# A change to a kernel

A Trainium2 kernel in raw Bass. Each change is traced through the code before it is run; then its result is given, and at the end why.

## The inputs

From the reference program:

~~~python
D_MODEL = 1024
BATCH = 1
SEQ = 512
DEPTH = 1
N_META = 16
POOL_WIDTH = D_MODEL // 2
POOL_WINDOWS = (2, 4, 8, 16)
POOL_GROUP = POOL_WIDTH // len(POOL_WINDOWS)
N_HEADS = 8
HEAD_DIM = 64
ATTN_WIDTH = N_HEADS * HEAD_DIM
Q_BLOCK = 128
RMS_EPS = 1e-6
IN_SIZES = (POOL_WIDTH, POOL_WIDTH, ATTN_WIDTH, ATTN_WIDTH, ATTN_WIDTH, ATTN_WIDTH, N_HEADS, D_MODEL, D_MODEL)
N_IN = 2 * POOL_WIDTH + 4 * ATTN_WIDTH + N_HEADS + 2 * D_MODEL
N_HEADS_2 = D_MODEL // HEAD_DIM
N_SB_HEADS = N_HEADS_2 // 2
N_CA_HEADS = N_HEADS_2 - N_SB_HEADS
D_SB = N_SB_HEADS * HEAD_DIM
D_CA = N_CA_HEADS * HEAD_DIM
D_IN = 3 * D_SB + 3 * D_CA
D_FF = 4 * D_MODEL
CHUNK = 64
LEFT_CHUNKS = 8
BAND = (LEFT_CHUNKS + 1) * CHUNK
REL_CLIP = 128
N_REL = 2 * REL_CLIP + 1
EPS = 1e-6
NEG_INF = -1e30
_drawn_inputs = setup_inputs
def setup_inputs(seed=0):
    out = dict(first_inputs(seed))
    for name, value in second_inputs(seed + 1).items():
        if name != "x":
            out[name + "_2"] = value
    return out
def setup_inputs(seed=0):
    import zlib
    import numpy as np
    out = dict(_drawn_inputs(seed))
    spreads = {}
    factors = {'meta_tokens': 3.465,
     'norm_g': 6.23,
     'final_norm_g': 2.872,
     'g_norm1_2': 8.0,
     'g_q_2': 8.0,
     'g_k_2': 8.0,
     'rel_bias_2': 8.0,
     'g_norm2_2': 8.0,
     'b_ada_2': 3.408}
    for name, (base, spread) in spreads.items():
        noise = np.random.default_rng([zlib.crc32(name.encode()), seed]).standard_normal(out[name].shape)
        drawn = base * np.exp(spread * noise) if base else spread * noise
        out[name] = __import__('jax').numpy.asarray(drawn.astype(out[name].dtype))
    for name, factor in factors.items():
        out[name] = (out[name] * factor).astype(out[name].dtype)
    return out
~~~

## The kernel

This version passes the check below. Parts that the changes do not touch are left out, as marked.

~~~python
from contextlib import ExitStack
import concourse.bass as bass
from concourse import mybir
F32 = mybir.dt.float32
F32R = mybir.dt.float32r
ALU = mybir.AluOpType
ACT = mybir.ActivationFunctionType
AX = mybir.AxisListType
D = 1024
SEQ = 512
META = 16
TOK = META + SEQ
UNIT = 2048
RATE_CA, RATE_SB, RATE_WO = 1.5, 2, 2.5
NEG = -1.0e30
EPS = 1e-6
# ... lines 17 to 19 left out
    ada = [("ada", "w_ada_2", kt, g) for g in range(3) for kt in range(8)]
    out = [("rows", "w_in", kh, C_V) for kh in range(2)]
    out += [("cols", "w_in", C_ZA + 256 * j, C_ZA + 256 * j + 128) for j in range(2)]
    for kind, p in ORDER_1:
# ... lines 24 to 52 left out
class Sig:
    def __init__(self, sem, step):
        self.sem, self.step, self.n = sem, step, 0
    def now(self):
        return (self, self.n)
class Lane:
    def __init__(self):
        self.ops, self.seen = [], {}
    def __call__(self, method, *args, w=(), s=None, **kw):
        need = {}
        stack = [w]
# ... lines 64 to 77 left out
    def run(self, eng):
        for need, method, args, kw, s in self.ops:
            for sig, v in need:
                eng.wait_ge(sig.sem, v)
            ins = method(*args, **kw)
            if s is not None:
# ... lines 84 to 97 stand in the diff
    A, V, G, T, SY = nc.scalar, nc.vector, nc.gpsimd, nc.tensor, nc.sync
    with ExitStack() as ctx:
        def sb(name, shape, dt=F32, where=ctx):
            return where.enter_context(nc.sbuf_tensor(name, shape, dt))
        sigs = {}
        def S(name, step=1):
            if name not in sigs:
                sigs[name] = Sig(ctx.enter_context(nc.semaphore("s_" + name)), step)
            return sigs[name]
        def DS(name):
            return S(name, 16)
        pe, act, dve, pool, sp = Lane(), Lane(), Lane(), Lane(), Lane()
        psum = ctx.enter_context(nc.psum_tensor("psum", [128, 8, 512], F32))
        banks = [Bank(psum[:, i, :]) for i in range(8)]
        NR, NH = 3, 2
        raw = sb("raw", [128, NR, UNIT])
        wh = sb("wh", [128, NH, UNIT], F32R)
        wl = sb("wl", [128, NH, UNIT], F32R)
        hh = sb("hh", [128, 8, TOK], F32R)
        hl = sb("hl", [128, 8, TOK], F32R)
        ah = sb("ah", [128, 8, SEQ], F32R)
# ... lines 119 to 132 stand in the diff
        ccol = sb("ccol", [128, 4, 8])
# ... lines 134 to 150 stand in the diff
        landed, slot_free, parts_of, done, ada = {}, {}, {}, {}, {"free": None}
        def load():
            n = st["dma"]
            if n < len(units):
                st["dma"] += 1
# ... lines 156 to 163 left out
            def piece(i):
                def run():
                    c = slice(512 * i, 512 * i + 512)
                    ada["t"][i] = dve(V.scalar_tensor_tensor, acc[:, c], raw[:, n % NR, c], cact[:, kt:kt + 1],
                                      acc[:, c], ALU.mult, ALU.add, w=[landed[n], ada["t"][i], t_cact],
                                      s=S("v_acc"))
                    if i == 3:
                        slot_free[n] = ada["t"][3]
                        load()
                        if kt == 7:
                            ada["ready"] = (g, ada["t"][3])
                return run
# ... lines 176 to 178 left out
        def split_next():
# ... lines 180 to 182 left out
            n = st["split"]
            if n >= len(units):
                return
            st["split"] += 1
            w = st["w"]
# ... lines 188 to 206 stand in the diff
                return
            ring = st["ring"]
            g, tk = ada.pop("ready")
            ends = []
            for hf in range(2):
# ... lines 212 to 221 left out
                else:
# ... lines 223 to 228 left out
                    src = b.ap[:, 0:16].rearrange("p (a b) -> p a b", b=2)[:, :, 0]
                    if which in (0, 3):
                        t2 = dve(V.tensor_copy, cols[:, j, :], src, w=t, s=S("v_ada"))
                    else:
                        t2 = dve(V.scalar_tensor_tensor, cols[:, j, :], src, 1.0, c_g1 if which == 1 else c_g2,
                                 ALU.add, ALU.mult, w=[t, t_small], s=S("v_ada"))
                    b.free = [t2]
# ... lines 236 to 242 stand in the diff
        def fill(n):
            st["due"] += n
            while st["due"] >= 1:
                st["due"] -= 1
                if queue:
                    queue.pop(0)()
# ... lines 249 to 266 stand in the diff
                    self.left -= 1
                if self.left == 4:
                    ada_finish()
            def over(self, t):
                done[self.w] = t
                pump(1)
        def three(bank, lh, ll, rh, rl, first, last, w=None, s=None):
            pe(T.matmul, bank, lh, rh, start=first, stop=False, skip_group_check=True, w=w)
            pe(T.matmul, bank, lh, rl, start=False, stop=False, skip_group_check=True)
            return pe(T.matmul, bank, ll, rh, start=False, stop=last, skip_group_check=True, s=s)
        def group_cols(u, bank, src, src_tok, sub=0, base=None, nk=8, c0=0, n=SEQ, k0=0):
            for k in range(nk):
                o = (k * 256 + sub * 128) if base is None else base + 128 * k
                t = three(bank.ap[:, 0:n], u.h[:, o:o + 128], u.l[:, o:o + 128], src[0][:, k0 + k, c0:c0 + n],
                          src[1][:, k0 + k, c0:c0 + n], k == 0, k == nk - 1,
                          w=[src_tok[k0 + k], u.t[o // 512], bank.free if k == 0 else None],
                          s=S("t_mm") if k == nk - 1 else None)
                if n == SEQ:
                    if k % 2:
                        u.slot()
                    fill(st["rate"])
            return t
        def group_rows(src, src_tok, tiles, bank_of, evac, khs=(0, 1), before=None, mid=None):
# ... lines 290 to 313 left out
        def split_sb(hi, lo, src, w):
            t1 = act(A.activation, hi, src, ACT.Copy, w=w, s=S("a_hi"))
            return [t1, dve(V.tensor_tensor, lo, src, hi.bitcast(F32), ALU.subtract, w=[t1, w], s=S("v_lo"))]
        def rstd(w, i, n, inv, rows=128):
            v = sm[0:rows, i:i + n]
            t = pool(G.tensor_scalar, v, v, inv, EPS, ALU.mult, ALU.add, w=w, s=S("p_ms"))
            return pool(G.tensor_tensor, v, v, half[0:rows, 0:n], ALU.pow, w=[t, t_const], s=S("p_rstd"))
        def square_sum(src, i, w, rows=128):
# ... lines 322 to 324 left out
        def transposed(tiles, ring, take):
            toks = {}
            def one(kt):
                b = ring.next()
                for i, (src, tk) in enumerate(tiles):
                    t = pe(T.transpose, b.ap[:, 128 * i:128 * i + 128], src[:, 128 * kt:128 * kt + 128],
                           ident[:, :], w=[tk, t_const, b.free if i == 0 else None],
                           s=S("t_tp") if i == len(tiles) - 1 else None)
                toks[kt] = take(kt, b, t)
            def ahead(kt):
                while len(toks) < min(8, kt + 4):
                    one(len(toks))
            return toks, ahead
        first = ExitStack()
        xt = sb("xt", [128, 4, D], where=first)
        xm = sb("xm", [META, D], where=first)
        wfb = sb("wfb", [128, 8, 128], where=first)
        wfh = sb("wfh", [128, 8, 128], F32R, where=first)
# ... lines 343 to 354 stand in the diff
            r = rstd(t, 310 + i, 1, 1.0 / D, rows)
            t2 = dve(V.tensor_scalar, src, src, sm[0:rows, 310 + i:311 + i], None, ALU.mult, w=r, s=S("v_xn"))
            normed.append((src, t2))
        bm = banks[4]
# ... lines 359 to 368 left out
        bm.free = [t1, t_hm]
        def take_first(kt, b, t):
            g, o = c_ng[:, kt:kt + 1], hh[:, kt, META:TOK]
            t1 = act(A.activation, o, b.ap, ACT.Copy, scale=g, w=t, s=S("a_hi"))
            t2 = dve(V.scalar_tensor_tensor, hl[:, kt, META:TOK], b.ap, g, o.bitcast(F32), ALU.mult,
# ... lines 374 to 380 stand in the diff
        class Att:
            def __init__(self, kind, m, v2, p_sb, pt, tring, oring, sring, ybase, after=None):
                self.kind, self.m, self.v2, self.p, self.pt = kind, m, v2, p_sb, pt
                self.tring, self.oring, self.sring, self.ybase = tring, oring, sring, ybase
# ... lines 385 to 393 left out
                self.prepare, self.begun = None, set()
            def score(self, h, i):
                m, kind, n = self.m, self.kind, 128 * (i + 1)
                if i == 3 and h < 7 and self.prepare:
# ... lines 398 to 421 stand in the diff
                old = self.tok.get(4 * h + i - 16)
# ... lines 423 to 470 stand in the diff
                i0, rows, w = max(j, 0), (128 if j >= 0 else META), 512 - 128 * max(j, 0)
                for i in range(i0, 4):
                    o = self.off[i] + (self.m + 128 * j if j >= 0 else 0)
# ... lines 474 to 546 stand in the diff
                        queue.append(scores.pop(0))
            queue.extend(scores)
            if att:
                last_head.append((att, h))
# ... lines 551 to 569 left out
        ub, us, pw = mis[:, 0:528], (mis[:, 528:1056], mis[:, 1056:1584]), mis[:, 1584:2096]
        za = gt.rearrange("p a b -> p (a b)").rearrange("p (a b) -> p a b", a=4)
# ... lines 572 to 574 left out
        b1 = ExitStack()
        v2 = sb("v2", [128, 5, 8, 128], F32R, where=b1)
        p_sb = sb("p_sb", [128, 2, 4 * META + 1280], where=b1)
# ... lines 578 to 588 stand in the diff
            fg.extra[h] = (cb[:, i, :], sp(SY.dma_start, cb[:, i, :], crows[h:h + 1, :].to_broadcast([128, TOK]),
                                           w=[t_crow, first_over, fg.used.get(h - 2)], s=DS(f"d_cb{i}")))
# ... lines 591 to 597 stand in the diff
                t = three(b.ap[:, 0:n], wfh[:, k, :], wfl[:, k, :], hh[:, k, c0:c0 + n], hl[:, k, c0:c0 + n],
                          k == 0, k == 7, w=[tw, h_tok[k], b.free], s=S("t_mm") if k == 7 else None)
        dve(V.tensor_scalar, fa[:, 0:META], fmb.ap[:, 0:META], c_bf, None, ALU.add, w=[t, t_small], s=S("v_f"))
        ta = dve(V.tensor_scalar, fa[:, META:TOK], fb.ap, c_bf, None, ALU.add, w=t, s=S("v_f"))
        fb.free, fmb.free = [ta], [ta]
# ... lines 603 to 611 left out
        fg.pfree = first_over
# ... lines 613 to 626 left out
        for j in range(2):
            u = Unit()
            for sub in range(2):
                b = pr.next()
                t = group_cols(u, b, hs, h_tok, sub, c0=META)
                fg.za[2 * j + sub] = (za[:, 2 * j + sub, :], gate(za[:, 2 * j + sub, :], b, t, None))
# ... lines 633 to 643 stand in the diff
            i = p % 2
            u = Unit()
            scored(fg, p - 2)
            old = [fg.pair_over.get(p - 2), first_over]
            b = pr.next()
# ... lines 649 to 673 stand in the diff
                tt = dve(V.tensor_tensor, dst[:, lo:TOK], src[:, lo:TOK], src[:, lo - dd:TOK - dd], ALU.add,
                         w=tt, s=S("v_u"))
                src = dst
            pd = us[(p + 1) % 2][:, META:TOK]
            tt = dve(V.scalar_tensor_tensor, pd, src[:, META:TOK], 1.0 / (2 << p), ub[:, META:TOK], ALU.mult,
# ... lines 679 to 695 left out
        used = {"us": None, "ub": None}
        for kind, p in ORDER_1:
# ... lines 698 to 708 left out
        for e_ in range(4):
# ... lines 710 to 719 left out
            if e_ == 0:
# ... lines 721 to 728 left out
                gf = sb("gf", [128, D], where=w1)
                w1a = ExitStack()
                mh = sb("mh", [128, 8, SEQ], F32R, where=w1a)
                ml = sb("ml", [128, 8, SEQ], F32R, where=w1a)
# ... lines 733 to 739 stand in the diff
                b = pr.next()
                t = group_cols(u, b, (ah, al), at_tok, base=dd * 1024, nk=4)
                t1 = dve(V.tensor_tensor, mt[:, 0, :], b.ap, sg[:, 2 * dd, :], ALU.mult,
# ... lines 743 to 753 left out
        at_free[0] = t
        t1s, normed, chains, t_kept, m_over = {}, {}, [], [], []
# ... lines 756 to 776 left out
        def evac_out(ch):
            def evac(i, b, t):
# ... lines 779 to 781 left out
                if ch:
                    tick()
                    chains.append(both_norms(i))
# ... lines 785 to 791 stand in the diff
        m_over.append(t)
        while chains:
            tick()
        def take_mod(j, old):
            def take(kt, b, t):
                o, d = kt % 2, two[:, kt % 2, :]
                t0 = dve(V.tensor_scalar, d, b.ap, cols[:, j + 1, kt:kt + 1], cols[:, j, kt:kt + 1], ALU.mult,
                         ALU.add, w=[t, mod_tok[{0: 0, 2: 3}[j]], mod_tok[{0: 1, 2: 4}[j]], two_used[o]],
                         s=S("v_two"))
                b.free = [t0]
                two_used[o] = split_sb(hh[:, kt, 0:SEQ], hl[:, kt, 0:SEQ], d, [t0, old])
# ... lines 803 to 811 stand in the diff
        p_sb = sb("p_sb2", [128, 2, 1280], where=b2)
        pth = sb("pth2", [128, 1280], F32R, where=b2)
        ptl = sb("ptl2", [128, 1280], F32R, where=b2)
        q_sb = sb("q_sb2", [128, 2, SEQ], where=b2)
        k_sb = sb("k_sb2", [128, 2, SEQ], where=b2)
# ... lines 817 to 824 stand in the diff
            return [t_kept, S("t_tp").now(), S("a_sq").now(), S("v_xn").now()]
        ca.vfree = norm_over
        def table(h):
# ... lines 828 to 830 left out
        ca.prepare = table
# ... lines 832 to 836 left out
        sbk.vfree = lambda: x1_over
        ca.pfree = sbk.pfree = x1_over
        st["rate"] = RATE_CA
        qs = [(q_sb[:, i, :], k_sb[:, i, :]) for i in range(2)] + [(mis[:, 1024:1536], mis[:, 1536:2048])]
        def place(g):
            if g >= 3:
                att, p = (ca, g - 3) if g < 7 else (sbk, g - 7)
                scored(att, p)
# ... lines 845 to 857 stand in the diff
            got = []
            for sub in range(2):
                b = pr.next()
                t = group_cols(u, b, hs2, h_tok, sub)
                t1 = act(A.activation, qk[sub], b.ap, ACT.Copy, scale=(0.125, 1.0)[sub],
                         w=[t, old], s=S("a_q"))
# ... lines 864 to 878 stand in the diff
                         (0.125, 1.0)[sub], ALU.mult, ALU.mult, w=[t, ts, old, t_small], s=S("v_q"))
# ... lines 880 to 923 stand in the diff
        for p in range(4):
            project_sb(p)
        push_head(None, None)
        w2 = ExitStack()
        kp = {}
# ... lines 929 to 949 left out
        normed = {}
# ... lines 951 to 959 left out
        def evac_o(ch):
            add = add_gated(0, ch)
            def evac(i, b, t):
                add(i, b, t)
                if ch:
                    tick()
                    chains.append(norm_again(i))
# ... lines 967 to 973 stand in the diff
        t = group_rows((ah, al), at_tok, tiles, [banks[4], banks[5], banks[6], mine], evac_o(1), (1, 0))
        x1 = kp["x"]
        at_free[0] = t
        h_over = S("t_mm").now()
# ... lines 978 to 987 stand in the diff
        s_used = [[ca.used[6], ca.used[7]]] * 2
        t_out = []
        for q in range(4):
# ... lines 991 to 1047 left out
def kernel(x, meta_tokens, norm_g, w_in, b_forget, pool_w, pool_scale, w_up_pool, w_up_attn, w_out, final_norm_g,
# ... lines 1049 to 1054 left out
    def columns(v):
        return np.ascontiguousarray(np.asarray(v).reshape(-1, 128).T)
    def packed(unit):
        kind, name, p, q = unit
# ... lines 1059 to 1070 left out
    far = np.clip(384 + np.arange(128)[:, None] - np.arange(512)[None, :], -128, 128) + 128
    rel = np.asarray(rel_bias_2)[0][:, far]
    arrays = {
        "x": np.asarray(x)[0],
# ... lines 1075 to 1090 stand in the diff
    nc = bacc.Bacc("TRN2", target_bir_lowering=False, num_devices=1, dynamic_dma_scratch_size=1024)
    args = [nc.dram_tensor("in_" + n, v.shape, mybir.dt.from_np(v.dtype), kind="ExternalInput").ap()
            for n, v in arrays.items()]
    out = nc.dram_tensor("out", (SEQ, D), F32, kind="ExternalOutput").ap()
# ... lines 1095 to 1097 left out
~~~

## The check

Each version is built for the chip and then run in the instruction-level simulator with its race detector on. The run must end, and the outputs must be finite and agree with the reference within bounds. A version can fail by a data race, a semaphore race, a deadlock, NaN or inf, wrong values, a read of memory that it has not written, or a refusal by the build. The simulator fills memory that was never written with NaN and refuses most reads of bytes that still belong to an earlier tile.

## Change 1, to the kernel above

~~~diff
--- before.py
+++ after.py
@@ -84,14 +84,19 @@
                 ins.then_inc(s.sem, s.step)
 class Bank:
     def __init__(self, ap):
-        self.ap, self.free = ap, []
+        self.ap, self.free, self.busy = ap, [], False
+    def freed(self, *tokens):
+        self.free, self.busy = list(tokens), False
 class Ring:
-    def __init__(self, banks):
-        self.banks, self.n = banks, 0
+    def __init__(self, banks, flush):
+        self.banks, self.n, self.flush = banks, 0, flush
     def next(self):
         self.n += 1
-        return self.banks[(self.n - 1) % len(self.banks)]
-def program(nc, x, meta, wall, wf, bf, poolw, pscale, ng, fng, cvec, bada, gn1, gn2, gqk, rel, out):
+        b = self.banks[(self.n - 1) % len(self.banks)]
+        while b.busy:
+            self.flush()
+        return b
+def program(nc, x, meta, wall, wf, poolw, params, fng, bada, rel, out):
     units = plan()
     crows = nc.dram_tensor("c_rows", (8, TOK), F32, kind="Internal").ap()
     kept = nc.dram_tensor("x_kept", (4, 128, D), F32, kind="Internal").ap()
@@ -119,14 +124,15 @@
         al = sb("al", [128, 8, SEQ], F32R)
         ident = sb("ident", [128, 128])
         ones = sb("ones", [128, TOK])
-        blk = sb("blk", [128, 2])
+        blk = sb("blk", [128, 128])
+        eps = sb("eps", [128, 1])
         mis = sb("mis", [128, 2112])
         gt = sb("gt", [128, 2, D])
         sgt = sb("sgt", [128, 2056])
         two = sb("two", [128, 2, SEQ])
         tmp = sb("tmp", [128, 2, SEQ])
         cols = sb("cols", [128, 4, 8])
-        prm = sb("prm", [128, 56])
+        prm = sb("prm", [128, 39])
         cact = sb("cact", [128, 8])
         half = sb("half", [128, 16])
         sm = sb("sm", [128, 512])
@@ -134,17 +140,15 @@
         acc = mis[:, 0:2048]
         c_ng, c_ps, c_g1, c_g2, c_c, c_gqk, c_bf = (prm[:, 0:8], prm[:, 8:12], prm[:, 12:20], prm[:, 20:28],
                                                     prm[:, 28:36], prm[:, 36:38], prm[:, 38:39])
-        for dst, src in ((c_ng, ng), (c_ps, pscale), (c_g1, gn1), (c_g2, gn2), (c_c, cvec), (c_gqk, gqk),
-                         (c_bf, bf)):
-            t_small = act(A.dma_start, dst, src, s=DS("d_small"))
         pool(G.memset, ones[:, :], 1.0, s=S("p_const"))
         pool(G.memset, half[:, :], -0.5, s=S("p_const"))
+        pool(G.memset, eps[:, :], EPS, s=S("p_const"))
         t = pool(G.memset, ident[:, :], 0.0, s=S("p_const"))
         pool(G.affine_select, out=ident[:, :], in_=ident[:, :], compare_op=ALU.not_equal, fill=1.0, base=0,
              pattern=[[-1, 128]], channel_multiplier=1, w=t, s=S("p_const"))
         t = pool(G.memset, blk[:, :], 0.0, s=S("p_const"))
-        pool(G.memset, blk[0:64, 0:1], 1.0, w=t, s=S("p_const"))
-        t_const = pool(G.memset, blk[64:128, 1:2], 1.0, w=t, s=S("p_const"))
+        pool(G.memset, blk[0:64, 0:64], 1.0, w=t, s=S("p_const"))
+        t_const = pool(G.memset, blk[64:128, 64:128], 1.0, w=t, s=S("p_const"))
         st = {"dma": 0, "split": 0, "w": 0, "use": 0, "rate": 0, "due": 0, "ring": None,
               "last": sum(u[0] != "ada" for u in units) - 1}
         bg = []
@@ -188,19 +192,21 @@
             st["w"] += 1
             i, parts = w % NH, parts_of.setdefault(w, [])
             def piece(j):
-                def run():
-                    old = done.get(w - NH)
-                    c = slice(512 * j, 512 * j + 512)
-                    r = raw[:, n % NR, c]
-                    t1 = act(A.activation, wh[:, i, c], r, ACT.Copy, w=[landed[n], old], s=S("a_wh"))
-                    t2 = dve(V.tensor_tensor, wl[:, i, c], r, wh[:, i, c].bitcast(F32), ALU.subtract, w=[t1, old],
-                             s=S("v_wl"))
-                    parts.append([t1, t2])
+                c = slice(512 * j, 512 * j + 512)
+                r = raw[:, n % NR, c]
+                def upper():
+                    parts.append([act(A.activation, wh[:, i, c], r, ACT.Copy, w=[landed[n], done.get(w - NH)],
+                                      s=S("a_wh"))])
+                def lower():
+                    t = parts[j]
+                    t.append(dve(V.tensor_tensor, wl[:, i, c], r, wh[:, i, c].bitcast(F32), ALU.subtract,
+                                 w=[t[0], done.get(w - NH)], s=S("v_wl")))
                     if j == 3:
-                        slot_free[n] = [t1, t2]
+                        slot_free[n] = list(t)
                         load()
-                return run
-            bg.extend(piece(j) for j in range(4))
+                return upper, lower
+            (u0, l0), (u1, l1), (u2, l2), (u3, l3) = (piece(j) for j in range(4))
+            bg.extend((u0, u1, l0, u2, l1, u3, l2, l3))
         mod_tok = {}
         def ada_finish():
             if "ready" not in ada:
@@ -236,7 +242,19 @@
                 ends.append(t)
                 mod_tok[which] = t2
             ada["free"] = ends
-        queue = []
+        queue, pend = [], []
+        def flush():
+            for g in list(pend):
+                if next(g, True):
+                    pend.remove(g)
+        def rotating(bk):
+            return Ring(bk, flush)
+        def begin(g):
+            next(g)
+            pend.append(g)
+        def settle():
+            while pend:
+                flush()
         def pump(left):
             for _ in range(-(-len(bg) // max(left, 1))):
                 bg.pop(0)()
@@ -249,18 +267,22 @@
         def drain():
             while queue:
                 queue.pop(0)()
+            settle()
+        class Parts:
+            def __init__(self, w):
+                self.parts = parts_of[w]
+            def __getitem__(self, j):
+                while len(self.parts) <= j or len(self.parts[j]) < 2:
+                    bg.pop(0)()
+                return self.parts[j]
         class Unit:
             def __init__(self):
                 w = self.w = st["use"]
                 st["use"] += 1
                 self.h, self.l = wh[:, w % NH, :], wl[:, w % NH, :]
-                pump(1)
-                while st["w"] <= w:
+                while st["w"] <= min(w + 1, st["last"]):
                     split_next()
-                    pump(1)
-                if w < st["last"]:
-                    split_next()
-                self.t, self.left = parts_of[w], 8
+                self.t, self.left = Parts(w), 8
             def slot(self):
                 if self.left:
                     pump(self.left)
@@ -343,12 +365,11 @@
         wfl = sb("wfl", [128, 8, 128], F32R, where=first)
         fa, fe, fc = (sgt[:, TOK * i:TOK * i + TOK] for i in range(3))
         t_m = act(A.dma_start, xm[:, :], meta, s=DS("d_xm"))
+        t_small = act(A.dma_start, prm[:, :], params, s=DS("d_small"))
         t_x = [sp(SY.dma_start, xt[:, i, :], x[128 * i:128 * i + 128, :], s=DS(f"d_x{i}")) for i in range(4)]
         t_wf = act(A.dma_start, wfb[:, :, :], wf, s=DS("d_wf"))
         for _ in range(NR):
             load()
-        t = act(A.activation, sm[:, 300:308], c_c, ACT.Sigmoid, w=t_small, s=S("a_c"))
-        t_cact = dve(V.tensor_tensor, cact[:, :], c_c, sm[:, 300:308], ALU.mult, w=[t, t_small], s=S("v_c"))
         normed = []
         for i, (src, tk, rows) in enumerate([(xm[:, :], t_m, META)] + [(xt[:, i, :], t_x[i], 128) for i in range(4)]):
             t = square_sum(src, 310 + i, tk, rows)
@@ -374,7 +395,7 @@
                      ALU.subtract, w=[t1, t], s=S("v_lo"))
             b.free = [t1, t2]
             return [t1, t2, t_hm]
-        h_tok, ahead = transposed(normed[1:], Ring([banks[5], banks[6], banks[4]]), take_first)
+        h_tok, ahead = transposed(normed[1:], rotating([banks[5], banks[6], banks[4]]), take_first)
         hs = (hh, hl)
         tw = split_sb(wfh[:, :, :], wfl[:, :, :], wfb[:, :, :], t_wf)
         at_tok, at_free = {}, [None]
@@ -398,24 +419,30 @@
                     self.prepare(h + 1)
                 par = 64 * (h % 2)
                 self.begun.add(4 * h + i)
-                q, k, km, ready = self.qk[h // 2]
+                while len(self.qk[h // 2][2]) < 2:
+                    flush()
+                q, k, ready = self.qk[h // 2]
                 ql = q[par:par + 64, 128 * i:128 * i + 128]
                 P = self.p[:, h % 2, self.off[i]:self.off[i] + m + n]
                 b = self.sring.next()
                 over = [b]
-                if m:
-                    if n == 512:
-                        over, both = [banks[4], banks[5]], psum[:, 4:6, :].rearrange("p a b -> p (a b)")
-                        mb, sc, rb = both[:, 512 - m:512], both[:, 512 - m:512 + n], both[:, 512:512 + n]
-                    else:
-                        mb, sc, rb = b.ap[:, 0:m], b.ap[:, 0:m + n], b.ap[:, m:m + n]
-                    pe(T.matmul, mb, ql, km[par:par + 64, :], start=True, stop=True, skip_group_check=True,
+                kp = k[par:par + 64, 0:m + n]
+                if m + n <= 512:
+                    sc = b.ap[:, 0:m + n]
+                    t = pe(T.matmul, sc, ql, kp, start=True, stop=True, skip_group_check=True,
+                           w=[ready, b.free], s=S("t_sc"))
+                else:
+                    while banks[4].busy or banks[5].busy:
+                        flush()
+                    over, c = [banks[4], banks[5]], (m + n) // 2
+                    sc = psum[:, 4:6, :].rearrange("p a b -> p (a b)")[:, 512 - c:512 + c]
+                    pe(T.matmul, sc[:, 0:c], ql, kp[:, 0:c], start=True, stop=True, skip_group_check=True,
                        w=[ready, [o.free for o in over]])
-                else:
-                    sc = rb = b.ap[:, 0:n]
-                t = pe(T.matmul, rb, ql, k[par:par + 64, 0:n], start=True, stop=True, skip_group_check=True,
-                       w=[ready, [o.free for o in over]], s=S("t_sc"))
+                    t = pe(T.matmul, sc[:, c:2 * c], ql, kp[:, c:2 * c], start=True, stop=True,
+                           skip_group_check=True, s=S("t_sc"))
                 self.pair_over[h // 2] = t
+                for o in over:
+                    o.busy = True
                 old_p = [self.pused.get(self.h0 + h - 2), self.pfree]
                 c = 320 + 4 * ((4 * h + i) % 16)
                 mx, su, nmx = sm[:, c:c + 1], sm[:, c + 1:c + 2], sm[:, c + 2:c + 3]
@@ -423,48 +450,55 @@
                 diag = P[:, m + n - 128:m + n]
                 if kind == "sb":
                     g = self.extra[(4 * h + i) % 2]
+                    while g["busy"]:
+                        flush()
+                    g["busy"] = True
+                    yield
                     gg = g["ap"][:, 512 - n:512]
                     t1 = act(A.activation, P, sc, ACT.Sigmoid, w=[t, old_p], s=S("a_s"))
                     t1b = act(A.activation, gg, sc, ACT.Sigmoid, scale=-1.0, w=g["free"], s=S("a_s"))
-                    b.free = [t1b]
+                    b.freed(t1b)
                     t2a = pool(G.affine_select, out=diag, in_=diag, compare_op=ALU.is_gt, fill=0.0, base=0,
                                pattern=[[-1, 128]], channel_multiplier=1, w=t1, s=S("p_s"))
                     gd = g["ap"][:, 384:512]
                     t2 = pool(G.affine_select, out=gd, in_=gd, compare_op=ALU.is_gt, fill=1.0, base=0,
                               pattern=[[-1, 128]], channel_multiplier=1, w=t1b, s=S("p_s"))
                     yield
+                    yield
                     t3 = dve(V.tensor_tensor_scan, gg[:, ::-1], gg[:, ::-1], ones[:, 0:n], 1.0, ALU.mult, ALU.mult,
                              w=[t2, t1b, t_const], s=S("v_s"))
                     yield
                     t4 = dve(V.tensor_tensor, P, P, g["ap"][:, 513 - n:513], ALU.mult, w=[t3, t2, g["one"]],
                              s=S("v_p"))
-                    g["free"] = [t4]
+                    g["free"], g["busy"] = [t4], False
                     self.tok[4 * h + i] = t4
                     return
+                yield
+                t2 = None
                 if kind == "fg":
                     cb, cbt = self.extra[h]
                     t1 = dve(V.scalar_tensor_tensor, P, sc, ccol[:, i, h:h + 1], cb[:, 0:m + n], ALU.add,
                              ALU.subtract, w=[t, old_p, cbt, t_cc], s=S("v_s"))
-                    for o in over:
-                        o.free = [t1]
-                    self.used[h] = t1
                     t2 = pool(G.affine_select, out=diag, in_=diag, compare_op=ALU.is_ge, fill=NEG, base=0,
                               pattern=[[-1, 128]], channel_multiplier=1, w=t1, s=S("p_s"))
-                    yield
-                    t3 = dve(V.tensor_reduce, nmx, P, AX.X, ALU.max, negate=True, w=[t2, old], s=S("v_m"))
                 else:
                     bt, btt = self.extra[h]
                     t1 = dve(V.tensor_tensor_reduce, out=P, in0=sc, in1=bt[:, 512 - n:512], scale=1.0,
                              scalar=-3.0e38, op0=ALU.add, op1=ALU.max, accum_out=mx, w=[t, old_p, btt, old],
                              s=S("v_s"))
-                    b.free = [t1]
-                    self.used[h] = t1
-                    yield
+                for o in over:
+                    o.freed(t1)
+                self.used[h] = t1
+                yield
+                if kind == "fg":
+                    t3 = dve(V.tensor_reduce, nmx, P, AX.X, ALU.max, negate=True, w=[t2, old], s=S("v_m"))
+                else:
                     t3 = dve(V.tensor_scalar, nmx, mx, -1.0, None, ALU.mult, w=t1, s=S("v_m"))
-                t4 = act(A.activation, P, P, ACT.Exp, bias=nmx, accum_out=su, w=[t3, t1, t2 if m else None],
-                         s=S("a_s"))
+                yield
+                t4 = act(A.activation, P, P, ACT.Exp, bias=nmx, accum_out=su, w=[t3, t1, t2], s=S("a_s"))
                 yield
                 t5 = dve(V.reciprocal, mx, su, w=t4, s=S("v_m"))
+                yield
                 self.tok[4 * h + i] = act(A.activation, P, P, ACT.Copy, scale=mx, w=[t5, t4], s=S("a_p"))
             def turn(self, h, j):
                 b = self.tring.next()
@@ -474,73 +508,81 @@
                     t = pe(T.transpose, b.ap[:, 128 * (i - i0):128 * (i - i0) + 128], self.p[:, h % 2, o:o + 128],
                            ident[:, :], w=[self.tok[4 * h + i], b.free if i == i0 else None],
                            s=S("t_tp") if i == 3 else None)
-                if j == 3:
-                    self.pused[self.h0 + h] = t
+                self.pused[self.h0 + h] = t
+                b.busy = True
                 o = self.ptoff[j]
                 ph, pl = self.pt
                 old = [self.ptused.get(j), self.pfree]
+                yield
                 t1 = act(A.activation, ph[0:rows, o:o + w], b.ap[0:rows, 0:w], ACT.Copy, w=[t, old], s=S("a_pt"))
+                yield
                 t2 = dve(V.tensor_tensor, pl[0:rows, o:o + w], b.ap[0:rows, 0:w], ph[0:rows, o:o + w].bitcast(F32),
                          ALU.subtract, w=[t1, t, old], s=S("v_pt"))
-                b.free = [t1, t2]
+                b.freed(t1, t2)
                 self.ptt[j] = [t1, t2]
             def value(self, h, j):
                 i0, rows, w, o = max(j, 0), (128 if j >= 0 else META), 512 - 128 * max(j, 0), self.ptoff[j]
                 ph, pl = self.pt
                 lhs = self.v2[0:rows, (j if j >= 0 else 4), h, :]
-                start = (j == -1) if self.m else (j == 0)
-                if start:
+                end = j == (-1 if self.m else 0)
+                if j == 3:
                     self.o["bank"] = self.oring.next()
                 b = self.o["bank"]
-                pe(T.matmul, b.ap[:, 128 * i0:512], lhs, ph[0:rows, o:o + w], start=start, stop=False,
-                   skip_group_check=True, w=[self.ptt[j], self.vtok, b.free if start else None])
-                t = pe(T.matmul, b.ap[:, 128 * i0:512], lhs, pl[0:rows, o:o + w], start=False, stop=(j == 3),
+                pe(T.matmul, b.ap[:, 128 * i0:512], lhs, ph[0:rows, o:o + w], start=(j == 3), stop=False,
+                   skip_group_check=True, w=[self.ptt.pop(j), self.vtok, b.free if j == 3 else None])
+                t = pe(T.matmul, b.ap[:, 128 * i0:512], lhs, pl[0:rows, o:o + w], start=False, stop=end,
                        skip_group_check=True, s=S("t_pv"))
                 self.ptused[j] = t
-                if j == 3:
-                    par = 64 * (h % 2)
-                    t1 = act(A.activation, tmp[0:64, 0, :], b.ap[64:128, :], ACT.Copy,
-                             w=[t, S("v_tmp").now(), S("a_sq").now()], s=S("a_o"))
-                    t2 = dve(V.tensor_tensor, tmp[par:par + 64, 1, :], b.ap[0:64, :], tmp[0:64, 0, :], ALU.add,
-                             w=[t1, t, self.o.get(0)], s=S("v_tmp"))
-                    b.free = [t1, t2]
-                    if par:
-                        o = tmp[:, 1, :]
-                        if self.kind == "fg":
-                            z, zt = self.za[h // 2]
-                            t2 = dve(V.tensor_tensor, o, o, z, ALU.mult, w=[t2, zt], s=S("v_tmp"))
-                        p = self.ybase + h // 2
-                        self.o[0] = at_tok[p] = split_sb(ah[:, p, :], al[:, p, :], o, [t2, at_free[0]])
-        pend, lag, last_head = [], [], []
-        def flush():
-            for one in list(pend):
-                if next(one[1], True):
-                    pend.remove(one)
+                if end:
+                    b.busy = True
+                    begin(self.output(h, b, t))
+            def output(self, h, b, t):
+                par, o, p = 64 * (h % 2), tmp[:, 1, :], self.ybase + h // 2
+                yield
+                t1 = act(A.activation, tmp[0:64, 0, :], b.ap[64:128, :], ACT.Copy,
+                         w=[t, S("v_tmp").now(), S("a_sq").now()], s=S("a_o"))
+                yield
+                t2 = dve(V.tensor_tensor, tmp[par:par + 64, 1, :], b.ap[0:64, :], tmp[0:64, 0, :], ALU.add,
+                         w=[t1, t, self.o.get(0)], s=S("v_tmp"))
+                b.freed(t1, t2)
+                if not par:
+                    return
+                yield
+                if self.kind == "fg":
+                    z, zt = self.za[h // 2]
+                    t2 = dve(V.tensor_tensor, o, o, z, ALU.mult, w=[t2, zt], s=S("v_tmp"))
+                    yield
+                t1 = act(A.activation, ah[:, p, :], o, ACT.Copy, w=[t2, at_free[0]], s=S("a_hi"))
+                yield
+                t2 = dve(V.tensor_tensor, al[:, p, :], o, ah[:, p, :].bitcast(F32), ALU.subtract,
+                         w=[t1, t2, at_free[0]], s=S("v_lo"))
+                self.o[0] = at_tok[p] = [t1, t2]
+        lag, last_head = [], []
         def do_score(att, h, i):
             def run():
                 flush()
-                g = att.score(h, i)
-                next(g)
-                pend.append((att, g))
+                begin(att.score(h, i))
             return run
         def do_turn(att, h, j):
             def run():
                 flush()
-                while any(4 * h + i not in att.tok for i in range(4)):
+                while any(4 * h + i not in att.tok for i in range(max(j, 0), 4)):
                     flush()
-                att.turn(h, j)
+                begin(att.turn(h, j))
             return run
         def do_value():
             def run():
                 flush()
                 att, h, j = lag.pop(0)
+                while j not in att.ptt:
+                    flush()
                 att.value(h, j)
             return run
         def push_head(att, h):
             scores = [do_score(att, h, i) for i in (3, 2, 1, 0)] if att else []
             if last_head:
                 a, ph = last_head.pop()
-                for r, j in enumerate(([-1] if a.m else []) + [0, 1, 2, 3]):
+                for j in [3, 2, 1, 0] + ([-1] if a.m else []):
                     queue.append(do_turn(a, ph, j))
                     queue.append(lambda x=(a, ph, j): lag.append(x) or (len(lag) > 2 and do_value()()))
                     if scores:
@@ -578,11 +620,10 @@
         pth = sb("pth", [128, 1280 + SEQ], F32R, where=b1)
         ptl = sb("ptl", [128, 1280 + SEQ], F32R, where=b1)
         q_sb = sb("q_sb", [128, 2, SEQ], where=b1)
-        k_sb = sb("k_sb", [128, 2, SEQ], where=b1)
-        km_sb = sb("km_sb", [128, 2, META], where=b1)
+        k_sb = sb("k_sb", [128, 2, TOK], where=b1)
         cb = sb("cb", [128, 2, TOK], where=b1)
-        tring = Ring([banks[3], banks[6]])
-        fg = Att("fg", META, v2, p_sb, (pth, ptl), tring, Ring([banks[2], banks[7]]), Ring([banks[4], banks[5]]), 4)
+        tring = rotating([banks[3], banks[6]])
+        fg = Att("fg", META, v2, p_sb, (pth, ptl), tring, rotating([banks[2], banks[7]]), rotating([banks[4], banks[5]]), 4)
         fg.vfree = lambda: S("t_tp").now()
         def row_of_c(h):
             i = h % 2
@@ -591,7 +632,9 @@
         fg.prepare = row_of_c
         group_rows(hs, h_tok, [META, META + 128, META + 256, META + 384, 0], banks[0:4] + [banks[7]],
                    value_parts(fg, [128, 128, 128, 128, META]), before=ahead)
-        pr = Ring(banks[0:2])
+        pr = rotating(banks[0:2])
+        t = act(A.activation, sm[:, 300:308], c_c, ACT.Sigmoid, w=t_small, s=S("a_c"))
+        t_cact = dve(V.tensor_tensor, cact[:, :], c_c, sm[:, 300:308], ALU.mult, w=[t, t_small], s=S("v_c"))
         fb, fmb = banks[5], banks[6]
         for (b, c0, n) in ((fmb, 0, META), (fb, META, SEQ)):
             for k in range(8):
@@ -633,11 +676,23 @@
             u.over(t)
             if j == 0:
                 t_cp, t_cc = columns_of_c()
-        def meta_cols(u, sub, dst, w):
-            b = tring.next()
-            t = group_cols(u, b, hs, h_tok, sub, c0=0, n=META)
-            b.free = [act(A.activation, dst, b.ap[:, 0:META], ACT.Copy, w=[t, w], s=S("a_m"))]
-            return b.free[0], t
+        def group_all(u, sub, dst, w):
+            both, n = [pr.next(), tring.next()], TOK // 2
+            fg.tring = rotating([b for b in tring.banks if b is not both[1]])
+            for k in range(8):
+                o = k * 256 + sub * 128
+                for i, b in enumerate(both):
+                    t = three(b.ap[:, 0:n], u.h[:, o:o + 128], u.l[:, o:o + 128], hh[:, k, n * i:n * i + n],
+                              hl[:, k, n * i:n * i + n], k == 0, k == 7,
+                              w=[h_tok[k], u.t[o // 512], b.free if k == 0 else None],
+                              s=S("t_mm") if k == 7 else None)
+                if k % 2:
+                    u.slot()
+                fill(st["rate"])
+            for i, b in enumerate(both):
+                b.free = [act(A.activation, dst[:, n * i:n * i + n], b.ap[:, 0:n], ACT.Copy, w=[t, w], s=S("a_m"))]
+            fg.tring = tring
+            return both[1].free[0], t
         st["rate"] = 1
         late = []
         def project_qk(p):
@@ -649,25 +704,17 @@
             t = group_cols(u, b, hs, h_tok, 0, c0=META)
             tq = act(A.activation, q_sb[:, i, :], b.ap, ACT.Copy, scale=0.125, w=[t, old], s=S("a_q"))
             b.free = [tq]
-            b = pr.next()
-            t = group_cols(u, b, hs, h_tok, 1, c0=META)
-            tk = act(A.activation, k_sb[:, i, :], b.ap, ACT.Copy, w=[t, old], s=S("a_q"))
-            b.free = [tk]
-            tm, t = meta_cols(u, 1, km_sb[:, i, :], old)
+            tk, t = group_all(u, 1, k_sb[:, i, :], old)
             u.over(t)
-            fg.qk[p] = (q_sb[:, i, :], k_sb[:, i, :], km_sb[:, i, :], [tq, tk, tm])
+            fg.qk[p] = (q_sb[:, i, :], k_sb[:, i, :], [tq, tk])
             push_pair(fg, p)
         def project_uz(p):
             i = p % 2
             u = Unit()
-            b = pr.next()
-            t = group_cols(u, b, hs, h_tok, 0, c0=META)
             if late:
-                late.pop()()
-            tu1 = act(A.activation, ub[:, META:TOK], b.ap, ACT.Copy, w=[t, used["ub"]], s=S("a_m"))
-            b.free = [tu1]
-            tu, t = meta_cols(u, 0, ub[:, 0:META], used["ub"])
-            src, lo, tt = ub, 0, [tu, tu1, used["us"]]
+                queue.insert(min(8, len(queue)), late.pop())
+            tu, t = group_all(u, 0, ub, used["ub"])
+            src, lo, tt = ub, 0, [tu, used["us"]]
             for s_ in range(p + 1):
                 dst, dd = us[s_ % 2], 1 << s_
                 lo += dd
@@ -733,7 +780,7 @@
                 t_x1 = [sp(SY.dma_start, x1[:, i, :], x[128 * i:128 * i + 128, :], w=b1_over, s=DS(f"d_x{i}"))
                         for i in range(4)]
                 t_gf = sp(SY.dma_start, gf[:, :], fng.to_broadcast([128, D]), w=b1_over, s=DS("d_gf"))
-                st["ring"] = Ring([banks[3], banks[6]])
+                st["ring"] = rotating([banks[3], banks[6]])
             u = Unit()
             for dd in range(2):
                 n = 2 * e_ + dd
@@ -785,7 +832,7 @@
             return evac
         for ch in range(2):
             bk = banks[0:4] if ch == 0 else [banks[4], banks[5], banks[7], banks[3]]
-            st["ring"] = Ring([banks[6]])
+            st["ring"] = rotating([banks[6]])
             t = group_rows((mh, ml), m_tok, [0, 128, 256, 384], bk, evac_out(ch))
         w1a.close()
         xn = sb("xn", [128, 4, D], where=w1)
@@ -803,9 +850,9 @@
                 return two_used[o]
             return take
         two_used = [mt_used, mt_used]
-        h_tok, ahead = transposed([normed[i] for i in range(4)], Ring(banks[0:4]), take_mod(0, m_over))
+        h_tok, ahead = transposed([normed[i] for i in range(4)], rotating(banks[0:4]), take_mod(0, m_over))
         w1.close()
-        st["ring"] = Ring([banks[3]])
+        st["ring"] = rotating([banks[3]])
         b2 = ExitStack()
         v_ca = sb("v_ca", [128, 4, 8, 128], F32R, where=b2)
         v_sb = sb("v_sb", [128, 4, 8, 128], F32R, where=b2)
@@ -817,8 +864,8 @@
         bt = (sgt[:, 0:512], sgt[:, 512:1024])
         gb = (sgt[:, 1024:1537], sgt[:, 1538:2051])
         sq = two
-        pr = Ring(banks[0:2])
-        tring, oring, sring = Ring([banks[3], banks[6]]), Ring([banks[2], banks[7]]), Ring([banks[4], banks[5]])
+        pr = rotating(banks[0:2])
+        tring, oring, sring = rotating([banks[3], banks[6]]), rotating([banks[2], banks[7]]), rotating([banks[4], banks[5]])
         ca = Att("ca", 0, v_ca, p_sb, (pth, ptl), tring, oring, sring, 4)
         sbk = Att("sb", 0, v_sb, p_sb, (pth, ptl), tring, oring, sring, 0, after=ca)
         def norm_over():
@@ -845,13 +892,13 @@
                 return qs[g % 3], att.pair_over[p]
             return qs[g % 3], [x1_over, ada["free"]]
         def other_banks():
+            settle()
             mine = ca.o["bank"]
             bk = [banks[0], banks[1], banks[3], banks[2] if mine is banks[7] else banks[7]]
             return mine, bk
         one = [pool(G.memset, gb[i][:, 512:513], 1.0, w=[sg_used[2], sg_used[3]], s=S("p_bt")) for i in range(2)]
-        sbk.extra = {i: {"ap": gb[i], "free": None, "one": one[i]} for i in range(2)}
-        wide = mis[:, 0:1024].rearrange("p (c f) -> p c f", f=64)
-        ss = {"sq": None, "wide": ada["free"]}
+        sbk.extra = {i: {"ap": gb[i], "free": None, "busy": False, "one": one[i]} for i in range(2)}
+        ss = {"sq": None}
         def project_sb(p):
             u = Unit()
             qk, old = place(4 + p)
@@ -864,15 +911,17 @@
                 b.free = [t1]
                 got.append(t1)
             u.over(t)
-            sbk.qk[p] = (*qk, None, got)
+            sbk.qk[p] = (*qk, got)
             push_pair(sbk, p)
         def project_ca(p):
             u = Unit()
             qk, old = place(p)
-            got, r = [], {}
+            got = []
+            before = ca.qk[p - 1][2] if p else [None, None]
             for sub in range(2):
                 b = pr.next()
                 t = group_cols(u, b, hs2, h_tok, sub)
+                assert len(before) == 2
                 ts = act(A.activation, sq[:, sub, :], b.ap, ACT.Square, w=[t, two_used[sub], ss["sq"]],
                          s=S("a_sqk"))
                 t1 = dve(V.tensor_scalar, qk[sub], b.ap, c_gqk[:, sub:sub + 1],
@@ -880,44 +929,28 @@
                 b.free = [ts, t1]
                 got.append((ts, t1))
             u.over(t)
-            ca.qk[p] = [*qk, None, []]
-            def sums():
+            ca.qk[p] = (*qk, [])
+            def scale(sub):
                 b = ca.tring.next()
-                for sub in range(2):
-                    for tt_ in range(4):
-                        c = 8 * sub + 2 * tt_
-                        t = pe(T.matmul, b.ap[:, c:c + 2], sq[:, sub, 128 * tt_:128 * tt_ + 128], blk[:, :],
-                               start=(c == 0), stop=(c == 14), skip_group_check=True,
-                               w=[got[sub][0], b.free, t_const], s=S("t_ss"))
-                ss["sq"] = t
-                t1 = dve(V.tensor_copy, sm[:, 400:416], b.ap[:, 0:16], w=[t, S("v_ss").now()], s=S("v_ss"))
-                b.free = [t1]
-                r["t"] = rstd(t1, 400, 16, 1.0 / 64)
-            def widen():
-                r["t"] = dve(V.tensor_copy, wide, sm[:, 400:416].unsqueeze(2).to_broadcast([128, 16, 64]),
-                             w=[r["t"], ss["wide"]], s=S("v_ss"))
-            def scale(sub):
-                def run():
-                    dst = qk[sub]
-                    b = ca.tring.next()
-                    for tt_ in range(4):
-                        c = 64 * (8 * sub + 2 * tt_)
-                        t = pe(T.matmul, b.ap[:, 128 * tt_:128 * tt_ + 128], mis[:, c:c + 128], ident[:, :],
-                               start=(tt_ == 0), stop=(tt_ == 3), skip_group_check=True,
-                               w=[r["t"], b.free, t_const], s=S("t_ss"))
-                    t1 = dve(V.tensor_tensor, dst, dst, b.ap, ALU.mult, w=[t, got[sub][1]], s=S("v_q"))
-                    b.free = [t1]
-                    ca.qk[p][3].append(t1)
-                    ss["wide"] = t
-                return run
-            for at, fn in ((2, sums), (14, widen), (18, scale(0)), (20, scale(1))):
-                queue.extend([flush] * (at - len(queue)))
-                queue.insert(at, fn)
+                b.busy = True
+                t = pe(T.matmul, b.ap, blk[:, :], sq[:, sub, :], start=True, stop=True,
+                       w=[got[sub][0], b.free, t_const], s=S("t_ss"))
+                yield
+                t1 = act(A.activation, sq[:, sub, :], b.ap, ACT.Ln, scale=1.0 / 64, bias=eps[:, :], w=t,
+                         s=S("a_ln"))
+                b.freed(t1)
+                t1 = act(A.activation, sq[:, sub, :], sq[:, sub, :], ACT.Exp, scale=-0.5, w=t1, s=S("a_ln"))
+                yield
+                ca.qk[p][2].append(dve(V.tensor_tensor, qk[sub], qk[sub], sq[:, sub, :], ALU.mult,
+                                       w=[t1, got[sub][1]], s=S("v_q")))
+                ss["sq"] = ca.qk[p][2][-1]
+            for sub in range(2):
+                queue.insert(min(2 * sub + 2, len(queue)), lambda sub=sub: flush() or begin(scale(sub)))
             push_pair(ca, p)
         for p in range(4):
             project_ca(p)
         mine, bk = other_banks()
-        ca.tring, ca.oring = Ring([banks[6]]), Ring([mine])
+        ca.tring, ca.oring = rotating([banks[6]]), rotating([mine])
         group_rows(hs2, h_tok, [0, 128, 256, 384], bk, value_parts(sbk, [128] * 4))
         ca.tring, ca.oring = tring, oring
         st["rate"] = RATE_SB
@@ -967,7 +1000,7 @@
             return evac
         mine, bk = other_banks()
         for a_ in (ca, sbk):
-            a_.tring, a_.oring = Ring([banks[6]]), Ring([mine])
+            a_.tring, a_.oring = rotating([banks[6]]), rotating([mine])
         tiles = [0, 128, 256, 384]
         st["rate"] = RATE_WO
         group_rows((ah, al), at_tok, tiles, bk, evac_o(0), (1, 0), mid=attention_over)
@@ -978,10 +1011,10 @@
         while chains:
             tick()
         two_used = [ss["sq"], ss["sq"]]
-        h_tok, ahead = transposed([normed[i] for i in range(4)], Ring(banks[0:4]), take_mod(2, h_over))
+        h_tok, ahead = transposed([normed[i] for i in range(4)], rotating(banks[0:4]), take_mod(2, h_over))
         r_sb = two
         tmp_used = {0: S("a_sq").now(), 1: S("a_sq").now()}
-        pr = Ring(banks[0:4])
+        pr = rotating(banks[0:4])
         r_used = [None, None]
         a_old = at_free[0]
         s2 = (sgt[:, 0:512], sgt[:, 512:1024])
@@ -1075,16 +1108,14 @@
         "meta": np.asarray(meta_tokens),
         "wall": np.stack([packed(u) for u in plan()]),
         "wf": f,
-        "bf": np.tile(np.asarray(b_forget)[0], 16).reshape(128, 1),
         "poolw": np.asarray(pool_w)[0].transpose(1, 0, 2).reshape(128, 512),
-        "pscale": columns(np.asarray(pool_scale)[0]),
-        "ng": columns(np.asarray(norm_g)[0]),
+        "params": np.concatenate([
+            columns(np.asarray(norm_g)[0]), columns(np.asarray(pool_scale)[0]), columns(np.asarray(g_norm1_2)[0]),
+            columns(np.asarray(g_norm2_2)[0]), columns(np.asarray(c_2)[0]),
+            np.stack([np.tile(np.asarray(g_q_2)[0], 2), np.tile(np.asarray(g_k_2)[0], 2)], 1),
+            np.tile(np.asarray(b_forget)[0], 16).reshape(128, 1)], 1),
         "fng": np.asarray(final_norm_g).reshape(1, D),
-        "cvec": columns(np.asarray(c_2)[0]),
         "bada": np.asarray(b_ada_2)[0].reshape(3, UNIT),
-        "gn1": columns(np.asarray(g_norm1_2)[0]),
-        "gn2": columns(np.asarray(g_norm2_2)[0]),
-        "gqk": np.stack([np.tile(np.asarray(g_q_2)[0], 2), np.tile(np.asarray(g_k_2)[0], 2)], 1),
         "rel": rel,
     }
     arrays = {n: np.ascontiguousarray(v) for n, v in arrays.items()}
~~~

### Trace

1. The diff in order.
 - `Bank` gains `busy` and `freed`, and `Ring.next` flushes while a bank is busy. The `program` arguments merge seven small inputs into `params`.
 - `blk` becomes [128,128], `eps` is new, and `prm` has 39 columns.
 - Weight splitting becomes `upper`/`lower` closures in staggered order. `begin`, `settle` and `Parts` appear, `flush` moves up, and `Unit.__init__` no longer pumps.
 - The params DMA and the Sigmoid/`t_cact` pair move.
 - `turn` becomes a staged generator, `score` gains stages, `output` is new, and the value order is 3,2,1,0,-1.
 - `k_sb` gets 528 columns and `km_sb` goes. `group_all` is new, and `late` is queued.
 - `project_ca` uses a `blk` matmul, then Ln and Exp, in place of sums/widen/scale.

2. Splitting. The order is u0,u1,l0,u2,l1,u3,l2,l3. `lower` j reads `parts[j]`, which `upper` j appended earlier. First trip: Unit 0 splits w=0 and w=1, leaving 16 closures. `u.t[0]` pops u0,u1,l0 and has two tokens. Middle: Unit w queues w+1, whose pieces overwrite slot (w-1)%2. `done.get(w-1)` is read when the piece runs, and `over` set it before Unit w existed. Last: `min(w + 1, st["last"])` stops the loop. This holds.

3. Can an ada group miss its finish? With one ada unit before a weight unit, bg holds 12. Slots pop 2,2,2,2 before `left == 4`, so all four ada pieces have run. With two, bg holds 16 and 8 pops also cover them. `plan` is left out, so the spacing is not established.

4. Generators. Only first segments call `next()` or `flush`, and `begin` appends the generator after that segment, so no generator is re-entered. Each busy bank belongs to a generator in `pend`. `g["busy"]` is released by the generator that owns it. `ptt.pop(j)` comes two turns after `turn(j)`, and the next head's `turn(j)` comes at least four later. No endless flush shows.

5. Does `row_of_c(h+1)`, issued in score(h,3), see `used[h-1]`? score(h-1,0) sets it at the first flush after begin, and `do_score` flushes before beginning score(h,3). It does.

6. Scores. For i=3, m+n=528 and c=264: columns 248:512 of bank 4 and 0:264 of bank 5. Each matmul stays in one bank. For i=2, 400 columns fit one bank. `kp` has meta first, which matches P's layout and `cb`.

7. Value order. j=3 starts with `start=True` on columns 384:512, and j=2 then writes 256:512 with start False. The Trainium skill's PSUM page says the first matmul clears written bits over the whole 2 KiB bank and the quadrants written. So 256:384 overwrites and 384:512 accumulates. M is 128, so all quadrants are covered, and j=-1 or 0 ends the group.

8. `output`. The odd head's lo comes by its fifth flush; the next even head writes `tmp[.., 1, :]` at its own second. At least five flushing items lie between their begins, so `self.o.get(0)` is current. `ah` and `al` wait on `at_free`.

9. P reuse. `pused` is rewritten at every turn, the last being j=-1 or 0. Scores of h+2 follow all turns of h in the queue. `turn` j waits for tok i>=j and transposes exactly those.

10. `group_all`. It takes one pr bank and one tring bank, and `fg.tring` drops the latter while fills run. Two halves of 264 cover 528. Both evacuations wait on the last t, and the returned act token is the later one.

11. `late` was called after eight fills, before the `us` writes. Now it sits at index 8 when the queue is long, so `group_all`'s eight pops leave it for the ninth, after the `us` adds are issued. Does it read `us` or set `used["us"]`? Its body is in left-out lines, so this stays open.

12. `project_ca`. The blk matmul sums squares per 64 rows onto all 64 partitions, then Ln(x/64+eps) and Exp(-0.5·). `eps` was set by an earlier memset than `t_const`, and PE waited on `t_const` before the Ln. Scales enter at 2 and at 3 or 4, or at 0 and 1 of an empty queue, ahead of the pair's scores. The next projection makes 12 pops before its assert, and three are enough after the second scale begins. `ss["sq"]` is then the last reader of both halves. `mis[:, 0:1024]` is no longer touched.

13. Space. Permanent buffers printed: 162,656 B. The b2 buffers listed add 61,440, giving 224,096. The limit is 229,376 less the 1,024 scratch, 228,352. Growth is under 600 B. It fits on the printed buffers.

14. Moved waits. The Sigmoid was the early ACT wait on `t_small`, and `t_cact` the early DVE wait. `take_first` reads `c_ng` on ACT with `w=t` and on DVE with `w=[t1, t]`, neither naming `t_small`. Both old waits now follow `group_rows`. Could the read race the params DMA? The meta-token block between also needs `c_ng`, and other printed readers (the first `v_f`, `v_ada`, `v_q`) name `t_small`. Its lines are left out. If it waits there, both engines are ordered; if not, that block's own read is a race.

15. `t_cact` itself is needed only by ada pieces, which accumulate into `acc`, the same `mis` bytes as `ub`. They therefore come after the pool phase, and the name is bound by then.

16. Weighing. No fault is certain on printed lines. The riskiest access is `take_first`'s read of `c_ng`, which does not name `t_small`; the unprinted meta block may order it. The next is the queued `late`. The tight places that can be followed (bank halves, clearing by `start=(j == 3)`, `used`, `ss["sq"]`) close. The forecast is a narrow pass, with a race on `prm` as the likeliest failure.

Verdict before the run: it passes the check (chance of passing: 60 in 100).

### Result

The version failed with a data race.

~~~text
RaceCondition: Single-core race (core 0)
WRITE(mis) without proper synchronization with prior op READ(mis) which is PE instruction #1057, but this WRITE is only synchronized with PE instructions through #1052.
Prior Instruction I-6747 :  PE Matmult wait:S[s_v_u]>=9 out=[dt.float32@psum_set+1536:[[4096, 128], [1, 512]]] in=[dt.float32@mis_set+1072:[[2112, 128], [1, 512]], dt.float32@mis_set+1840:[[2112, 128], [1, 128]]] start_tensor_calc=True stop_tensor_calc=True tile_size=(128, 128) tile_position=(0, 0)  update:S[s_t_y]++1
Current Instruction I-2769 : DVE TensorTensor wait:S[s_v_u]>=10 out=[dt.float32@mis_set+1059:[[2112, 128], [1, 525]]] in=[dt.float32@mis_set+531:[[2112, 128], [1, 525]], dt.float32@mis_set+529:[[2112, 128], [1, 525]]] op=AluOpType.add  update:S[s_v_u]++1
~~~

## Trying a fix

Step 11's open question. `s_v_u` 9 ends p=2; PE #1057 reads its `us[1]` (`mis` from 1072) in `late`. The p=3 add writes from 1059 and waits only for 10, `used["us"]` being stale. Index 7 keeps `late` queued, within `group_all`'s eight pops.

~~~diff
--- before.py
+++ after.py
@@ -713,5 +713,5 @@
             u = Unit()
             if late:
-                queue.insert(min(8, len(queue)), late.pop())
+                queue.insert(min(7, len(queue)), late.pop())
             tu, t = group_all(u, 0, ub, used["ub"])
             src, lo, tt = ub, 0, [tu, used["us"]]
~~~

At rate 1 the eighth fill pops index 7 before `used["us"]` is read, so the first add waits for the pool matmul, provided `late` sets that token, as is likely. Its bank should be the `tring` bank that `group_all` does not hold. No space or semaphore is added. The remaining risk is a later fault that this early stop hid, in the staged attention or `project_ca`. Chance of passing: 71 in 100.

The patched version passed the check.

The pass bears out the ordering, not behaviour on a chip, where the patched version was not run. The patch cures the fault: `late` stays queued, one place earlier. That its closure sets `used["us"]` was assumed from left-out lines. A full queue puts the product behind `group_all`'s last matmuls, on which `tu` waits. Index 7 leaves no pop to spare; calling `late.pop()()` before `tt` is built would need no count.

## Why change 1 failed

The deciding rule, from the Trainium skill's page "Trainium Architecture — The Big Picture", is that engines run in parallel and only semaphores order them. The kernel before the change called `late.pop()()` before it read `used["us"]` into `tt`, so the adds could wait for the product. A chip would be harmed: DVE may overwrite `us[1]` before or while PE reads it.

The trace in hindsight. Step 11 reached the place and counted it correctly for a long queue, but left the question open. Step 16 ranked it below `c_ng` and forecast a pass.

Printed lines pointed to the answer. `pd` lies in `us`, the next `project_uz` rewrites those buffers, and its adds are guarded by the tokens in `tt`: `used["us"]`, and `tu`, which reaches PE through `group_all`'s matmuls. Neither covers a product issued after them. The queue can be long, because each head pushes turns, value steps and scores.

The suspicion in step 14 was the wrong one to rank first. The patched version keeps those `take_first` reads and the same moved Sigmoid, and its run showed no race on `prm`. That settles the simulator only.

To carry over. When an immediate call becomes a queued closure, count the pops before the next code that reads the token the closure should set. If the closure can come later, that token gives the overwrite no wait on the closure's read, and some other chain of waits must order the two.
